# A change to a kernel

A Trainium2 kernel in raw Bass. Each change is traced through the code before it is run; then its result is given, and at the end why.

## The inputs

From the reference program:

~~~python
D_MODEL = 1024
BATCH = 1
SEQ = 256
DEPTH = 4
CHUNK = 64
N_MIXERS = 3
HEAD_DIM = 64
N_HEADS = D_MODEL // HEAD_DIM
D_FF = -(-8 * D_MODEL // (3 * 256)) * 256
RMS_EPS = 1e-6
ROPE_THETA = 10000.0
RW_DECAY_LORA = max(32, int(round(1.8 * D_MODEL ** 0.5 / 32)) * 32)
RW_AAA_LORA = max(32, int(round(1.8 * D_MODEL ** 0.5 / 32)) * 32)
RW_MV_LORA = max(32, int(round(1.3 * D_MODEL ** 0.5 / 32)) * 32)
RW_GATE_LORA = max(32, int(round(0.6 * D_MODEL ** 0.8 / 32)) * 32)
RW_GN_EPS = HEAD_DIM * 1e-5
SB_QBLOCK = 128
DS_TOPK_MAX = 256
DS_IDX_HEADS = 8
DS_IDX_DIM = 64
DS_QBLOCK = CHUNK
DS_IN_WIDTH = 3 * D_MODEL + DS_IDX_HEADS * DS_IDX_DIM + DS_IDX_DIM + DS_IDX_HEADS
N_RWKV = (DEPTH + 2) // 3
N_SB = (DEPTH + 1) // 3
N_DSA = DEPTH // 3
DEPTH_2 = 2
GRID_W = 64
CTX_LEN = 256
EPS = 1e-6
N_MOD = 9
D_FF_2 = 2816
CONV_A_W = 256
CONV_A_K = 3
SGU_W = 256
SGU_GROUPS = 4
SGU_GROUP_W = SGU_W // SGU_GROUPS
CHUNK_2 = 128
DA_HEADS = 4
DA_HEAD_DIM = 64
CONF_W = 256
def setup_inputs(seed=0):
    out = dict(first_inputs(seed))
    for name, value in second_inputs(seed + 1).items():
        if name != "x":
            out[name + "_2"] = value
    return out
def setup_inputs(seed=0):
    import zlib
    import numpy as np
    out = dict(_drawn_inputs(seed))
    spreads = {}
    factors = {'norm_mix': 3.098,
     'norm_ffn': 3.861,
     'rw_w1': 8.0,
     'rw_w2': 8.0,
     'rw_a0': 3.478,
     'rw_v0': 8.0,
     'rw_v1': 3.573,
     'rw_v2': 3.525,
     'rw_k_k': 5.325,
     'rw_k_a': 3.224,
     'rw_ln_w': 7.197,
     'rw_ln_b': 7.513,
     'ds_q_norm': 8.0,
     'ds_k_norm': 8.0,
     'norm_g_2': 4.588,
     'sgu_b_2': 56.1,
     'lam_p_2': 3.077,
     'subln_g_2': 200.0,
     'conf_db_2': 64.0,
     'conf_ln_g_2': 200.0,
     'conf_ln_b_2': 200.0,
     'final_g_2': 23.686}
    for name, (base, spread) in spreads.items():
        noise = np.random.default_rng([zlib.crc32(name.encode()), seed]).standard_normal(out[name].shape)
        drawn = base * np.exp(spread * noise) if base else spread * noise
        out[name] = jnp.asarray(drawn.astype(out[name].dtype))
    for name, factor in factors.items():
        out[name] = (out[name] * factor).astype(out[name].dtype)
    return out
~~~

## The kernel

This version passes the check below. Parts that the changes do not touch are left out, as marked.

~~~python
from contextlib import ExitStack, contextmanager
import numpy as np
import concourse.bass as bass
import concourse.mybir as mybir
F32 = mybir.dt.float32
F32R = mybir.dt.float32r
ACT = mybir.ActivationFunctionType
ALU = mybir.AluOpType
AX_X = mybir.AxisListType.X
P = 128
S = 256
TT = S // P
D = 1024
C = D // P
# ... lines 15 to 20 left out
NCH = S // CHUNK
# ... lines 22 to 30 left out
RING = 4
# ... lines 32 to 57 left out
    def after(self, eng, sem, n=1):
        have = self.at(eng, sem) + n
        self.start(eng, sem, have)
        if (sem, name_of(eng)) in self.turns:
            i, per = self.turns[sem, name_of(eng)]
            assert have > 0
            return i * per + have
        return have if have > 0 else None
# ... lines 66 to 72 left out
        for sem, k in per.items():
# ... lines 74 to 93 left out
    return Projection(name, C, [(w, 0, 0, 1, 0, operand)], by_chunk=True)
def pair(name, w_a, col_a, kc_a, w_b, col_b, kc_b, n_out, operand_a, operand_b):
    return Projection(name, n_out // P, [(w_a, col_a, 0, kc_a, 0, operand_a), (w_b, col_b, 0, kc_b, 1, operand_b)])
def constants():
# ... lines 98 to 131 left out
    for lv in range(6):
        b = 2 ** lv
        parts[f"upper{lv}"] = ((j // b) % 2 == 0) & (i // b == j // b + 1)
        parts[f"lower{lv}"] = ((i // b) % 2 == 0) & (j // b == i // b + 1)
# ... lines 136 to 162 left out
def build(nc, a, out, CONST_AT):
# ... lines 164 to 167 left out
    ADA_GROUPS = N_MOD * D // ADA_N
    ADA_FIRST = ADA_GROUPS - 4 * NCH
    ADA_SETS = 3
    with ExitStack() as ctx:
# ... lines 172 to 178 left out
        def sem(name):
            return ctx.enter_context(nc.semaphore(name))
# ... lines 181 to 206 left out
        W = []
# ... lines 208 to 237 left out
        after, repeat = counts.after, counts.repeat
# ... lines 239 to 260 left out
        ada_landed = [sem(f"ada_landed{i}") for i in range((ADA_SETS - 1) * RING)]
        hi_ready = sem("hi_ready")
        lo_ready = sem("lo_ready")
        panels_done = sem("panels_done")
        bank_free = sem("bank_free")
        operand_ready = sem("operand_ready")
        consts_set = sem("consts_set")
        vec_turned = sem("vec_turned")
        vec_ready = sem("vec_ready")
        x_turned = sem("x_turned")
        x_ready = sem("x_ready")
        squares_ready = sem("squares_ready")
        partial_squares = sem("partial_squares")
        last_square = sem("last_square")
        scaled_taken = sem("scaled_taken")
        gate_ready = sem("gate_ready")
        sums_ready = sem("sums_ready")
        std_ready = sem("std_ready")
        silu_ready = sem("silu_ready")
        hidden_ready = sem("hidden_ready")
        dve_step = sem("dve_step")
        act_step = sem("act_step")
        out_landed = sem("out_landed")
        head_in = sem("head_in")
        head_sums = sem("head_sums")
        head_taken = sem("head_taken")
        root_ready = sem("root_ready")
        lora_in = sem("lora_in")
        lora_mid = sem("lora_mid")
        lora_act = sem("lora_act")
        lora_out = sem("lora_out")
        lora_taken = sem("lora_taken")
        ada_rows = sem("ada_rows")
        ada_turned = sem("ada_turned")
        ada_ready = sem("ada_ready")
        direct_used = sem("direct_used")
        exp_ready = sem("exp_ready")
        decay_ready = sem("decay_ready")
        scan_in = sem("scan_in")
        gram_ready = sem("gram_ready")
        turned_ready = sem("turned_ready")
        turned_taken = sem("turned_taken")
        gram_taken = sem("gram_taken")
        inv_half = sem("inv_half")
        inv_half_taken = sem("inv_half_taken")
        inv_off = sem("inv_off")
        inv_taken = sem("inv_taken")
        rhs_ready = sem("rhs_ready")
        rhs_taken = sem("rhs_taken")
        sol_ready = sem("sol_ready")
        sol_taken = sem("sol_taken")
        chunk_out = sem("chunk_out")
# ... lines 313 to 318 stand in the diff
        exps_ready = sem("exps_ready")
        later_in = sem("later_in")
        later_ready = sem("later_ready")
        logit_ready = sem("logit_ready")
        att_ready = sem("att_ready")
        heads_out = sem("heads_out")
        heads_taken = sem("heads_taken")
        idx_ready = sem("idx_ready")
        idx_act = sem("idx_act")
        ds_squared = sem("ds_squared")
        ds_sums = sem("ds_sums")
        ds_roots = sem("ds_roots")
        idx_taken = sem("idx_taken")
        att_turned = sem("att_turned")
        att_turned_taken = sem("att_turned_taken")
        small_landed = sem("small_landed")
        small_ready = sem("small_ready")
        h_ready = sem("h_ready")
        hi_part = sem("hi_part")
        turn_in = sem("turn_in")
        turned_out = sem("turned_out")
        out_ready = sem("out_ready")
        ctx_landed = sem("ctx_landed")
        cond_ready = sem("cond_ready")
        lam_in = sem("lam_in")
        lam_sums = sem("lam_sums")
        lam_exp = sem("lam_exp")
        sgu_free = sem("sgu_free")
        sgu_landed = sem("sgu_landed")
        sgu_turned = sem("sgu_turned")
        sgu_copied = sem("sgu_copied")
        sgu_out = sem("sgu_out")
        glu_ready = sem("glu_ready")
        conf_ready = sem("conf_ready")
        conf_act = sem("conf_act")
        merged_step = sem("merged_step")
        da_scores = sem("da_scores")
        da_max = sem("da_max")
        da_exp = sem("da_exp")
        da_mix = sem("da_mix")
        da_turned = sem("da_turned")
        da_copied = sem("da_copied")
        da_out = sem("da_out")
        da_stored = sem("da_stored")
        da_sums = sem("da_sums")
        da_squared = sem("da_squared")
        da_banks = sem("da_banks")
        counts.start(nc.sync, lo_ready, -RING)
        counts.start(nc.tensor, bank_free, -RING)
        counts.start(nc.scalar, merged_step, -2)
        AH_v, AL_v = v3(AH, AW), v3(AL)
        A = (AH_v[:, :, 0:S], AL_v)
# ... lines 371 to 447 left out
        def steps_of(eng, g, per, step, peel=False, last_straight=False):
            full = g.steps // g.body
            first = 1 if peel or any(counts.at(eng, x) < 0 for x in per) else 0
            last = full - (1 if last_straight else 0)
            for s in range(first * g.body):
                step(s, s % g.body)
            if last - first > 1:
                with repeat(eng, last - first, per) as i:
                    for j in range(g.body):
                        step((i + first) * g.body + j, j)
                begin = last * g.body
# ... lines 459 to 495 left out
        def sp_panels(sp, name):
# ... lines 497 to 499 left out
            def step(s, j):
                for k in range(g.pps):
                    slot = (g.p0 + j * g.pps + k) % RING
                    if behind_direct and isinstance(s, int) and s * g.pps + k < RING:
                        last = int(order[at - 1].name[3:]) * ADA_GROUPS * RING + RING * (ADA_GROUPS - ADA_SETS)
                        sp.wait_ge(direct_used, last + s * g.pps + k + 1)
# ... lines 506 to 511 left out
        def pool_panels(pool, name):
            g = G[name]
            def step(s, j):
                for k, (_, _, _, nk, _, _) in enumerate(g.panels):
# ... lines 516 to 518 left out
                    pool.tensor_tensor(wlo[slot][:, 0:n], raw[slot][:, 0:n], whi[slot][:, 0:n],
                                                   ALU.subtract).then_inc(lo_ready, 1)
# ... lines 521 to 590 left out
        def dve_prepare(dve, host, s):
# ... lines 592 to 598 left out
            if (host, s) in FILL_AT:
# ... lines 600 to 604 left out
                def low(c):
                    dve.wait_ge(hi_part, after(dve, hi_part))
                    dve.scalar_tensor_tensor(u.lo(c), HALF_H[c % 2], u.shift(c), u.hi(c), ALU.add,
                                             ALU.subtract).then_inc(operand_ready, 1)
# ... lines 609 to 642 left out
        def dve_low_parts(dve, name, until):
            only_squares = FFN[name].gain is None
            for c in range(low_made[0], min(until, C - 1) if only_squares else until):
                dve.wait_ge(hi_part, after(dve, hi_part))
                if not only_squares:
                    dve.tensor_tensor(AL_v[:, c, :], SCALED, AH_v[:, c, 0:S], ALU.subtract).then_inc(operand_ready, 1)
# ... lines 649 to 655 left out
        def dve_shift_columns(dve, name):
# ... lines 657 to 662 left out
            dve.tensor_tensor(AH_v[:, :, S + 1:S + 2], m, AH_v[:, :, S:S + 1], ALU.subtract)
# ... lines 664 to 760 left out
        def take_copy(dve, dst, scale=None):
            def take(s, j, banks):
                o = dst[:, bass.ds(s * S, S)]
                if scale is None:
                    dve.tensor_copy(o, banks[0][:, 0:S]).then_inc(bank_free, 1)
                else:
                    dve.tensor_scalar(o, banks[0][:, 0:S], scale, None, ALU.mult).then_inc(bank_free, 1)
            return take
        def take_tokens(dve, dst):
            def take(s, j, banks):
                for tt in range(TT):
                    dve.tensor_copy(dst[:, tt, bass.ds(s * S, S)], banks[tt][:, 0:S]).then_inc(bank_free, 1)
            return take
        def take_residual(dve, x, gate=None):
            def take(s, j, banks):
                o = x[:, bass.ds(s * S, S)]
                if gate is None:
                    dve.tensor_tensor(o, o, banks[0][:, 0:S], ALU.add).then_inc(bank_free, 1)
                else:
                    dve.scalar_tensor_tensor(o, banks[0][:, 0:S], gate[:, bass.ds(s, 1)], o,
                                                          ALU.mult, ALU.add).then_inc(bank_free, 1)
            return take
        def split(dve, src, dst=None):
# ... lines 784 to 788 left out
            dve.tensor_tensor(lo[:, 0:n], src, hi[:, 0:n], ALU.subtract).then_inc(operand_ready, 1)
# ... lines 790 to 809 left out
        def dve_norm(dve, x, gain, h, shift=None, to_operand=True):
# ... lines 811 to 813 left out
            def rest(c):
# ... lines 815 to 817 left out
                if shift:
                    op = dve.scalar_tensor_tensor(AL[:, o], h[:, o], shift(c), AH_v[:, c, 0:S], ALU.add, ALU.subtract)
                else:
                    op = dve.tensor_tensor(AL[:, o], h[:, o], AH_v[:, c, 0:S], ALU.subtract)
# ... lines 822 to 891 left out
        def dve_ffn_explicit(dve, name):
            hidden = bank[5][:, 0:S]
            def take(s, j, banks):
                dve.wait_ge(silu_ready, after(dve, silu_ready))
                o = bass.ds(s * S, S)
                dve.tensor_tensor(hidden, silu[j % 2][:, :], banks[1][:, 0:S], ALU.mult).then_inc(bank_free, 2)
# ... lines 898 to 900 left out
                dve.tensor_tensor(HL[:, o], hidden, HH[:, o], ALU.subtract).then_inc(hidden_ready, 1)
# ... lines 902 to 904 left out
        def dve_ffn(dve, name):
# ... lines 906 to 917 left out
            def step(s, j):
                banks = [bank[(g.t0 + j * g.tiles + t) % RING] for t in range(g.tiles)]
                b = j % 2
                dve.wait_ge(panels_done, after(dve, panels_done))
                if f.shift is not None:
                    dve.tensor_reduce(offset[:, b:b + 1], banks[0][:, S:S + 2], AX_X, ALU.add)
                dve.tensor_tensor(bank[6][:, b * S:(b + 1) * S], banks[0][:, 0:S], RSTD[:, :], ALU.mult).then_inc(gate_ready, 1)
                dve.wait_ge(panels_done, after(dve, panels_done))
                if f.shift is not None:
                    dve.tensor_reduce(offset[:, 2:3], banks[1][:, S:S + 2], AX_X, ALU.add)
                dve.tensor_tensor(up, banks[1][:, 0:S], RSTD[:, :], ALU.mult).then_inc(bank_free, 2)
                dve.wait_ge(bank_free, after(dve, bank_free, 2))
                dve.wait_ge(silu_ready, after(dve, silu_ready))
                if f.shift is None:
                    op = dve.tensor_tensor(hidden, up, silu[b][:, :], ALU.mult)
                else:
                    op = dve.scalar_tensor_tensor(hidden, up, offset[:, 2:3], silu[b][:, :], ALU.add, ALU.mult)
                op.then_inc(dve_step, 1)
                dve.wait_ge(dve_step, after(dve, dve_step))
                o = bass.ds(s * S, S)
                dve.tensor_copy(HH[:, o], hidden).then_inc(dve_step, 1)
                dve.wait_ge(dve_step, after(dve, dve_step))
                dve.tensor_tensor(HL[:, o], hidden, HH[:, o], ALU.subtract).then_inc(hidden_ready, 1)
                dve.wait_ge(hidden_ready, after(dve, hidden_ready))
            counts.start(dve, bank_free, g.t0)
            steps_of(dve, g, {panels_done: 4, gate_ready: 0, silu_ready: 2, bank_free: 4, dve_step: 4, hidden_ready: 2}, step)
            dve.wait_ge(bank_free, tiles_of(f"{name}.up"))
        def pe_heads(pe, mat, src, chunks=C, first=4, ready=head_in):
            pe.wait_ge(ready, after(pe, ready))
            for c in range(chunks):
                mm = pe.matmul(bank[first + c // 2][:, (c % 2) * S:(c % 2 + 1) * S], mat, src[:, c * S:(c + 1) * S],
                               start=True, stop=True)
                if c % 2 or c == chunks - 1:
                    mm.then_inc(head_sums, 1)
        def dve_heads(dve, take, chunks=C, first=4):
            for c in range(0, chunks, 2):
                dve.wait_ge(head_sums, after(dve, head_sums))
                n = min(2, chunks - c) * S
                op = take(slice(c * S, c * S + n), bank[first + c // 2][:, 0:n])
            return op
        def act_inverse_root(act, t):
            act.activation(t, t, ACT.Ln).then_inc(act_step, 1)
            act.wait_ge(act_step, after(act, act_step))
            act.activation(t, t, ACT.Exp, scale=-0.5).then_inc(root_ready, 1)
        offset = sb("offset", 4)
        log_probe = sb("log_probe", 1)
        LAM = sb("LAM", 8)
        RW_H, RW_D, RW_XA, RW_XB, RW_R, RW_K, RW_A, RW_CUM, RW_G = W[0], W[1], W[2], CTX, W[3], W[4], W[6], W[7], W[8]
        RW_T, KEPT = W[8], LAM
        RW_Q, RW_P, RW_B, RW_Y, RW_BONUS = W[3], W[0], W[1], W[4], W[2]
        lora_wa, lora_g, lora_gv = silu[0], silu[1], hid
        WEND = sb("WEND", C * NCH)
        Q4 = 512
        GPQ = [CTX[:, k * 2 * Q4:(k + 1) * 2 * Q4].rearrange("p (c k t) -> p c k t", k=2, t=DH) for k in range(2)]
        PQ = front[:, :].rearrange("p (w n) -> p w n", w=4)[:, 0:4:3, :]
        BC = sb("BC", 2 * C * S, at=w_at[6])[:, :].rearrange("p (c n s t) -> p c n s t", n=NCH, s=2, t=CHUNK)
        work = [sb(f"scan{k}", Q4, at=l_at + k * Q4 * 4) for k in range(7)]
        IY, IX, IT, LOFF, RHS, TBC1, STATE = (t[:, :] for t in work)
        L_, VS, TBC = W[1][:, 0:Q4], [W[1][:, k * Q4:(k + 1) * Q4] for k in (1, 2)], [W[1][:, 3 * Q4:4 * Q4], TBC1]
        PAST = const("past")
        KK_MIN = 1e-24
        HALF = [slice(h * Q4 // 2, (h + 1) * Q4 // 2) for h in range(2)]
        INV_BANKS = [(bank[0], bank[3], bank[2]), (bank[1], bank[6], bank[4])]
        GRAM_BANKS = [(bank[5], bank[2]), (bank[6], bank[4])]
# ... lines 982 to 988 stand in the diff
        cond = sb("cond", C * 32)
        ada_tok = sb("ada_tok", ADA_N, at=a_at + C * AW * 4)
        both = [sb(f"both{l}", N_MOD * C * 2) for l in range(D2)]
        def rw_values(layer):
            return VF if layer == 0 else W[5]
        def lora_parts(layer):
            parts = [("w", RW_XB, lw1, L_W), ("a", RW_XB, la1, L_A)]
            if layer:
                parts.append(("v", RW_XA, lv1, L_V))
            return parts + [("g", RW_XB, lg1, L_G)]
        def sp_lora(sp, j):
            for t, w, n in ((lw1, "rw_w1", L_W), (la1, "rw_a1", L_A), (lg1, "rw_g1", L_G)):
                sp.dma_start(t[:, :].rearrange("p (c m) -> p c m", m=n),
                                            a[w][j].rearrange("(c p) m -> p c m", p=P)).then_inc(lora_landed, 16)
            sp.dma_start(lwa2[0:64, :], a["rw_w2"][j]).then_inc(lora_landed, 16)
            sp.dma_start(lwa2[64:128, :], a["rw_a2"][j]).then_inc(lora_landed, 16)
            sp.dma_start(lg2[:, :], a["rw_g2"][j][0:P, :]).then_inc(lora_landed, 16)
            sp.dma_start(lgv2[0:32, :], a["rw_g2"][j][P:L_G, :]).then_inc(lora_landed, 16)
            if j:
                sp.dma_start(lv1[:, :].rearrange("p (c m) -> p c m", m=L_V),
                                            a["rw_v1"][j - 1].rearrange("(c p) m -> p c m", p=P)).then_inc(lora_landed, 16)
                sp.dma_start(lgv2[32:64, :], a["rw_v2"][j - 1]).then_inc(lora_landed, 16)
        def pe_lora(pe, part, first=False):
            pe_lora_in(pe, part, first)
            pe_lora_out(pe, part)
        def pe_lora_in(pe, part, first=False):
            name, x, w1, n = part
            pe.wait_ge(lora_in, after(pe, lora_in))
            if not first:
                pe.wait_ge(lora_taken, after(pe, lora_taken, 4))
            base = {"w": 0, "a": 64, "v": 32, "g": 0}[name]
            m = min(n, P)
            w3 = w1[:, :].rearrange("p (c m) -> p c m", m=n)
            for c in range(C):
                mm = pe.matmul(bank[4][base:base + m, 0:S], w3[:, c, 0:m], x[:, c * S:(c + 1) * S],
                               start=c == 0, stop=c == C - 1)
            if n > P:
                for c in range(C):
                    mm = pe.matmul(bank[5][0:n - P, 0:S], w3[:, c, P:n], x[:, c * S:(c + 1) * S],
                                   start=c == 0, stop=c == C - 1)
            mm.then_inc(lora_mid, 1)
        def lora_banks(name):
            return bank[1:4] if name == "g" else bank[4:8]
        def pe_lora_out(pe, part, act_known=False):
            name = part[0]
            banks = lora_banks(name)
            if not act_known:
                pe.wait_ge(lora_act, after(pe, lora_act))
            for t in range(C):
                if t >= len(banks):
                    pe.wait_ge(lora_taken, after(pe, lora_taken))
                o, cols = banks[t % len(banks)][:, 0:S], slice(t * P, (t + 1) * P)
# ... lines 1041 to 1066 left out
        def act_lora_out(act, part, j):
            name = part[0]
            dst = {"w": RW_CUM, "a": RW_A, "v": RW_XA, "g": RW_G}[name]
            banks = lora_banks(name)
            for t in range(C):
                act.wait_ge(lora_out, after(act, lora_out))
                o, i = dst[:, t * S:(t + 1) * S], banks[t % len(banks)][:, 0:S]
# ... lines 1074 to 1126 left out
        def dve_entry(dve, layer):
# ... lines 1128 to 1137 left out
            for i in range(C + 2):
# ... lines 1139 to 1143 left out
                if 1 <= i <= C:
# ... lines 1145 to 1147 left out
                    dve.tensor_tensor(RW_D[:, o + 1:o + S], rw_h(c)[:, 0:S - 1], RW_H[:, o + 1:o + S],
                                      ALU.subtract).then_inc(dve_step, 1)
# ... lines 1150 to 1154 left out
                if i >= 2:
                    c = i - 2
                    dve.wait_ge(hi_part, after(dve, hi_part))
                    dve.tensor_tensor(AL_v[:, c, :], rw_mixed(c), AH_v[:, c, 0:S], ALU.subtract).then_inc(operand_ready, 1)
# ... lines 1159 to 1165 left out
        def act_rwkv(act, layer):
# ... lines 1167 to 1206 left out
            for ch in range(NCH):
# ... lines 1208 to 1214 left out
                for lv in range(1, 6):
                    for h, banks in zip(HALF, INV_BANKS):
                        act.wait_ge(inv_half, after(act, inv_half))
                        o, i = IT[:, h], banks[0][:, h]
                        if lv == 5:
                            o, i = blocks(o, lv, 1), blocks(i, lv, 1)
                        act.activation(o, i, ACT.Copy).then_inc(inv_half_taken, 1)
                    if lv == 2:
                        act.wait_ge(rhs_ready, after(act, rhs_ready))
                        act.activation(RHS, bank[5][:, :], ACT.Copy).then_inc(rhs_taken, 1)
                    if ch == 1 and lv < 5:
                        if lv == 1:
                            act.wait_ge(bonus_gated, after(act, bonus_gated))
                        for c in (2 * lv - 2, 2 * lv - 1):
                            cs = slice(c * S, (c + 1) * S)
                            op = act.activation(RW_G[:, cs], RW_G[:, cs], ACT.Copy, scale=vec("rw_ln_w", layer // 3, c))
                        if lv == 4:
                            op.then_inc(gate_scaled, 1)
                for h, banks in zip(HALF, INV_BANKS):
                    act.wait_ge(sol_ready, after(act, sol_ready))
                    for s, r in enumerate((slice(0, DH), slice(DH, P))):
                        act.activation(VS[s][r, h], banks[0][r, h], ACT.Copy, scale=-1.0).then_inc(sol_taken, 1)
                act_ada_rows(act, ADA_BANK, 4)
                for k, h in enumerate(HALF):
# ... lines 1239 to 1305 left out
        def blocks(t, lv, odd):
            return t.rearrange("p (m two w) -> p m two w", two=2, w=1 << lv)[:, :, odd, :]
        def pe_scan(pe, layer):
# ... lines 1309 to 1316 left out
            def fill():
                ch, v = visits[0] // VISITS, visits[0] % VISITS
                visits[0] += 1
                if v in ADA_VISITS:
                    if ch and v == 0:
                        pe.wait_ge(ada_ready, after(pe, ada_ready))
                    n = ADA_VISITS.index(v)
                    pe_ada_half(pe, ADA_FIRST + RING * ch + n // 2, n % 2, ADA_BANK)
                elif v == VISITS - 1:
                    pe_ada_turn(pe, ADA_BANK, 4)
            pe.wait_ge(scan_in, after(pe, scan_in))
            pe.wait_ge(ada_ready, after(pe, ada_ready))
            for ch in range(NCH):
# ... lines 1330 to 1333 left out
                last = ch == NCH - 1
# ... lines 1335 to 1338 left out
                def crossed(o, stat, mov, c):
                    for r, x in zip(SIDES, SIDES[::-1]):
                        mm = pe.matmul(sq(o, c, x), stat(c, r), mov(c, r), start=True, stop=True)
                    return mm
                def of(t):
                    return lambda c, r: tok(t, c, r)
                def eye(c, r):
                    return const("ident")[r, r]
                def keys(c, r):
                    return BC[r, c, ch].rearrange("p s t -> p (s t)")
                def queries(c, r):
                    return PQ[r, :, c * S + ch * CHUNK:c * S + (ch + 1) * CHUNK]
                def b_of(c, r):
                    return BC[r, c, ch, SIDES.index(r), :]
                for c in range(C):
                    mm = straight(bank[0], of(RW_P), b_of, c)
                    turn = crossed(bank[1], of(V), eye, c)
                for c in range(C // 2, C):
                    mm = crossed(bank[3], of(RW_P), b_of, c)
                mm.then_inc(gram_ready, 1)
                turn.then_inc(turned_ready, 1)
                if ch:
                    pe.wait_ge(y_taken, after(pe, y_taken))
                for h in range(2):
                    if ch:
                        pe.wait_ge(state_ready, after(pe, state_ready))
                    if ch and h:
                        pe.wait_ge(y_taken, after(pe, y_taken))
                    for c, r in halves[h]:
                        mm = pe.matmul(GRAM_BANKS[h][SIDES.index(r)][:, c % 4 * P:(c % 4 + 1) * P], keys(c, r), queries(c, r),
                                       start=True, stop=True)
                    mm.then_inc(gram_ready, 1)
                pe.wait_ge(turned_taken, after(pe, turned_taken))
                pe.wait_ge(gram_taken, after(pe, gram_taken))
                if not last:
                    for c, r in heads:
                        mm = pe.matmul(bank[1 - SIDES.index(r)][:, c * DH:(c + 1) * DH], keys(c, r), eye(c, r), start=True, stop=True)
                    mm.then_inc(turned_ready, 1)
                fill()
                for lv in range(1, 6):
                    fill()
                    pe.wait_ge(inv_taken, after(pe, inv_taken, 2))
                    if lv == 1 and not last:
                        pe.wait_ge(turned_taken, after(pe, turned_taken))
                    for k in range(C // 2):
                        for h, c in enumerate((k, k + C // 2)):
                            for r in SIDES:
                                o, y = sq(INV_BANKS[h][0], c, other(r) if h else r), sq(IY, c, r)
                                if lv == 5:
                                    o, y = blocks(o, lv, 1), blocks(y, lv, 1)
                                mm = pe.matmul(o, sq(LOFF, c, r), y, start=True, stop=True)
                    mm.then_inc(inv_half, 2)
                    fill()
                    fill()
# ... lines 1393 to 1398 stand in the diff
                            mm = pe.matmul(blocks(sq(INV_BANKS[h][1], c, r), lv, 1), sq(IX, c, x), blocks(sq(IT, c, x), lv, 1),
                                           start=True, stop=True)
                        return mm
                    def grow_x(h, c):
                        for r in SIDES:
# ... lines 1404 to 1426 stand in the diff
                        mm.then_inc(side_done, 1)
                    if lv == 2:
                        if ch:
                            pe.wait_ge(side_done, after(pe, side_done))
                        for c, r in heads:
                            x, s = other(r), SIDES.index(r)
                            mm = pe.matmul(sq(bank[5], c, r), GPQ[s][x, c, 0, :], sq(VS[s], c, x), start=not ch and c == 0, stop=c == C - 1)
                        mm.then_inc(rhs_ready, 1)
                pe.wait_ge(rhs_taken, after(pe, rhs_taken))
                for h in range(2):
                    fill()
                    pe.wait_ge(inv_taken, after(pe, inv_taken))
                    for c, r in halves[h]:
                        mm = pe.matmul(sq(INV_BANKS[h][0], c, r), sq(IY, c, r), sq(RHS, c, r), start=True, stop=True)
                    mm.then_inc(sol_ready, 1)
                firsts, lasts = (0, C // 2), (C // 2 - 1, C - 1)
                if ch:
                    for h in range(2):
                        for c, r in halves[h]:
                            mm = pe.matmul(sq(OUT_BANKS[h], c, r), sq(STATE, c, r), tok(RW_Q, c, r), start=c in firsts, stop=False)
                        mm.then_inc(side_done, 1)
                for h in range(2):
                    fill()
                    if ch:
                        pe.wait_ge(side_done, after(pe, side_done))
                    pe.wait_ge(sol_taken, after(pe, sol_taken, 2))
                    for c, r in halves[h]:
                        s = SIDES.index(r)
                        mm = pe.matmul(sq(OUT_BANKS[h], c, r), VS[s][:, c * DH:(c + 1) * DH], GPQ[s][:, c, 1, :],
                                       start=not ch and c in firsts, stop=c in lasts)
                    if not last:
                        for c, r in halves[h]:
                            s = SIDES.index(r)
                            mm = pe.matmul(sq(STATE_BANKS[h], c, r), TBC[s][:, c * DH:(c + 1) * DH], VS[s][:, c * DH:(c + 1) * DH],
                                           start=True, stop=True)
                    mm.then_inc(chunk_out, 1)
                fill()
            assert visits[0] == NCH * VISITS
            pe.wait_ge(ada_ready, after(pe, ada_ready))
        def pe_rwkv(pe, layer):
            parts = lora_parts(layer)
            pe_entry(pe, layer)
            if layer == 0:
                pe_small_tables(pe)
            pe.wait_ge(lora_landed, after(pe, lora_landed, 16 * (9 if layer else 7)))
            pe_lora(pe, parts[0], first=True)
            pe_panels(pe, f"rw{layer}.k")
            pe_lora(pe, parts[1])
            tile = pe_panels(pe, f"rw{layer}.v", by_hand=True)
            if layer:
                pe_lora_in(pe, parts[2])
            tile(0)
# ... lines 1479 to 1499 left out
            pe.wait_ge(centre_made, after(pe, centre_made))
            for p in range(4):
                if p % 2 == 0:
                    pe.wait_ge(head_in, after(pe, head_in))
                for c in range(2):
                    cs = slice((2 * p + c) * S, (2 * p + c + 1) * S)
                    mm = pe.matmul(CENTRED[p][:, c * S:(c + 1) * S], CENTRE[:, :], RW_Y[:, cs], start=True, stop=True)
                mm.then_inc(centred, 1)
            for p in range(4):
                pe.wait_ge(centre_squares, after(pe, centre_squares))
                for c in range(2):
                    cs = slice((2 * p + c) * S, (2 * p + c + 1) * S)
                    mm = pe.matmul(SPREAD[p][:, c * S:(c + 1) * S], const("headones"), RW_B[:, cs], start=True, stop=True)
                mm.then_inc(spread_ready, 1)
            pe.wait_ge(centred_taken, after(pe, centred_taken, 4))
            pe_first_tiles(pe, f"rw{layer}.out", FIRST_TILES)
            tile = pe_panels(pe, f"rw{layer}.out", by_hand=True, chunked=True)
            for s in range(FIRST_TILES, C):
                tile(s)
        def dve_scan(dve, layer):
            def masked(dst, src, mask):
                return dve.tensor_tensor(dst.rearrange("p (c t) -> p c t", t=DH), src.rearrange("p (c t) -> p c t", t=DH),
                                         const(mask).unsqueeze(1).to_broadcast([P, dst.shape[1] // DH, DH]), ALU.mult)
            def eye_minus(t):
                v = t.rearrange("p (c t) -> p c t", t=DH)
                return dve.scalar_tensor_tensor(v, v, -1.0, const("eye64").unsqueeze(1).to_broadcast([P, C, DH]),
                                                ALU.mult, ALU.add)
            wend = WEND[:, :].rearrange("p (c n) -> p c n", n=NCH)
            for ch in range(NCH):
                dve.wait_ge(gram_ready, after(dve, gram_ready))
                masked(L_, bank[0][:, :], "below")
                for h, b in zip(HALF, (bank[0], bank[3])):
                    op = masked(IX[:, h], b[:, h], "lower0")
                op.then_inc(gram_taken, 1)
                dve.wait_ge(gram_taken, after(dve, gram_taken))
                eye_minus(IX)
                for h in range(2):
                    dve.wait_ge(gram_ready, after(dve, gram_ready))
                    for s, r in enumerate((slice(0, DH), slice(DH, P))):
                        g = GRAM_BANKS[h][s][r, :].rearrange("p (c k t) -> p c k t", k=2, t=DH)[:, :, 0, :]
                        y = IY[r, HALF[h]].rearrange("p (c t) -> p c t", t=DH)
                        op = dve.tensor_tensor(y, g, const("upper0")[r, :].unsqueeze(1).to_broadcast([DH, C // 2, DH]), ALU.mult)
                op.then_inc(dve_step, 1)
                dve.wait_ge(dve_step, after(dve, dve_step))
                eye_minus(IY)
                for h in HALF:
                    masked(LOFF[:, h], L_[:, h], "lower1").then_inc(inv_taken, 1)
                for h in range(2):
                    for s in range(2):
                        g = GRAM_BANKS[h][s][:, :].rearrange("p (c t) -> p c t", t=P)
                        o = GPQ[s][:, h * C // 2:(h + 1) * C // 2].rearrange("p c k t -> p c (k t)")
                        dve.tensor_tensor(o, g, PAST.unsqueeze(1).to_broadcast([P, C // 2, P]), ALU.mult).then_inc(gram_taken, 1)
# ... lines 1552 to 1567 stand in the diff
                        for c in (2 * lv - 2, 2 * lv - 1):
                            cs = slice(c * S, (c + 1) * S)
                            op = dve.scalar_tensor_tensor(RW_BONUS[:, cs], RW_BONUS[:, cs], vec("rw_ln_b", layer // 3, c),
                                                          RW_G[:, cs], ALU.add, ALU.mult)
                        if lv == 4:
                            op.then_inc(bonus_gated, 1)
                            dve.wait_ge(bonus_gated, after(dve, bonus_gated))
                    elif ch == 0:
                        dve.scalar_tensor_tensor(CENTRE[:, :], const("headones"), -1.0 / DH, const("ident"),
                                                 ALU.mult, ALU.add).then_inc(centre_made, 1)
                for k, h in enumerate(HALF):
                    dve.wait_ge(chunk_out, after(dve, chunk_out))
                    cs = slice(k * C // 2, (k + 1) * C // 2)
                    if ch == NCH - 1:
                        continue
                    src = STATE_BANKS[k][:, h]
                    if ch:
                        dve.tensor_tensor(STATE[:, h], STATE[:, h], src, ALU.add).then_inc(dve_step, 1)
                        dve.wait_ge(dve_step, after(dve, dve_step))
                        src = STATE[:, h]
                    dve.tensor_tensor(STATE[:, h].rearrange("p (c t) -> p c t", t=DH), src.rearrange("p (c t) -> p c t", t=DH),
                                      wend[:, cs, ch:ch + 1].to_broadcast([P, C // 2, DH]), ALU.mult).then_inc(state_ready, 1)
                    dve.wait_ge(state_ready, after(dve, state_ready))
            dve.wait_ge(head_in, after(dve, head_in, 2))
        def dve_rwkv(dve, layer):
            j = layer // 3
            V = rw_values(layer)
            dve_entry(dve, layer)
            def mixed(k, dst):
                for c in range(C):
                    cs = slice(c * S, (c + 1) * S)
                    op = dve.scalar_tensor_tensor(dst[:, cs], RW_D[:, cs], vec("rw_mix", 6 * j + k, c), RW_H[:, cs],
                                                  ALU.mult, ALU.add)
                return op
            mixed(3, RW_XB).then_inc(lora_in, 1)
            dve.wait_ge(lora_in, after(dve, lora_in))
            mixed(1, RW_XA).then_inc(dve_step, 1)
            dve.wait_ge(dve_step, after(dve, dve_step))
            if layer == 0:
                dve_small_tables(dve)
            dve_take_r(dve, layer)
            split(dve, RW_XA)
            dve.wait_ge(lora_mid, after(dve, lora_mid))
            mixed(4, RW_XB).then_inc(lora_in, 1)
            dve.wait_ge(lora_in, after(dve, lora_in))
            op = mixed(2, RW_XA)
            if layer:
                op.then_inc(lora_in, 1)
                dve.wait_ge(lora_in, after(dve, lora_in))
            else:
                op.then_inc(dve_step, 1)
                dve.wait_ge(dve_step, after(dve, dve_step))
# ... lines 1620 to 1627 left out
            def blended_value(s, j, banks):
                o, first, ps = V[:, s * S:(s + 1) * S], VF[:, s * S:(s + 1) * S], banks[0][:, 0:S]
                dve.tensor_tensor(o, first, ps, ALU.subtract).then_inc(dve_step, 1)
# ... lines 1631 to 1691 left out
            def low(p):
                dve.wait_ge(hi_part, after(dve, hi_part))
                dve.tensor_tensor(OUTL[:, pairs[p]], SPREAD[p][:, :], OUTH[:, pairs[p]], ALU.subtract).then_inc(operand_ready, 2)
# ... lines 1695 to 1809 left out
        def dve_sb(dve, layer):
# ... lines 1811 to 1813 left out
            def masked(hd):
                b = hd % 4
                dve.wait_ge(exps_ready, after(dve, exps_ready))
                ps = bank[SB_BANK[b]][:, 0:SB_N]
                dve.scalar_tensor_tensor(SB_SP[b], ps, 0.0, SB_SP[b], ALU.max, ALU.add).then_inc(dve_step, 1)
                dve.wait_ge(dve_step, after(dve, dve_step))
                dve.tensor_tensor(SB_MASKED[b], SB_SP[b], const("earlier"), ALU.mult).then_inc(later_in, 1)
                dve.tensor_tensor(SB_LOG[hd % 8], ps, SB_SP[b], ALU.subtract).then_inc(dve_step, 1)
                dve.wait_ge(dve_step, after(dve, dve_step))
                dve.wait_ge(later_in, after(dve, later_in))
            def logits(hd):
                dve.wait_ge(later_ready, after(dve, later_ready))
                o = SB_LOG[hd % 8]
                dve.tensor_tensor(o, o, bank[6 + hd % 2][:, 0:SB_N], ALU.subtract).then_inc(logit_ready, 1)
# ... lines 1828 to 1831 left out
            def store(pair_):
# ... lines 1833 to 1837 left out
                dve.tensor_tensor(OUTL[:, cs], bank[c % 2][:, 0:S], OUTH[:, cs], ALU.subtract).then_inc(operand_ready, 1)
# ... lines 1839 to 1842 left out
            for st in range(G["sb.v"].steps):
                tile(st)
                if st == 1:
                    for hd in pairs[0]:
                        masked(hd)
            for g, pair_ in enumerate(pairs):
                for hd in pair_:
                    logits(hd)
                if g + 1 < len(pairs):
                    for hd in pairs[g + 1]:
                        masked(hd)
# ... lines 1854 to 2035 left out
        def dve_ds(dve, layer):
            dve_norm(dve, X, lambda c: vec("norm_mix", layer, c), W[0])
            def take_angles(dst, sine, gain=None, squared=False):
                def take(st, j, banks):
                    ps, cs = banks[0][:, 0:S], slice(st * S, (st + 1) * S)
# ... lines 2041 to 2166 left out
            def store(hd):
# ... lines 2168 to 2172 left out
                dve.tensor_tensor(OUTL[:, cs], bank[c % 2][:, 0:S], OUTH[:, cs], ALU.subtract).then_inc(operand_ready, 1)
# ... lines 2174 to 2323 left out
        def dve_lambda_out(dve, l):
            dve.wait_ge(lam_exp, after(dve, lam_exp))
            dve.tensor_tensor(LAM[:, 4:5], LAM[:, 1:2], LAM[:, 0:1], ALU.subtract).then_inc(dve_step, 1)
# ... lines 2327 to 2561 left out
        def pe_mix(pe, l, s):
# ... lines 2563 to 2603 left out
            score_at, _, turn_at, output_at, last = unit_steps(s)
            for n, b in enumerate(MERGE_ORDER[0:3]):
                tile = pe_panels(pe, f"{pre}.{b}out", by_hand=True)
                for st in range(C):
# ... lines 2608 to 2620 left out
                    if i == last + 1:
# ... lines 2622 to 2631 left out
        def act_mix(act, l, s):
# ... lines 2633 to 2676 left out
            score_at, _, turn_at, output_at, last = unit_steps(s)
            for n, b in enumerate(MERGE_ORDER[0:3]):
                tile = gated(b, by_hand=True)
                for st in range(C):
# ... lines 2681 to 2690 left out
                    if i == last:
                        act.wait_ge(da_stored, after(act, da_stored, NU))
                        act.activation(W[6][:, 0:4 * S], DO, ACT.Square).then_inc(da_squared, 1)
                    if i == last + 1:
# ... lines 2695 to 2708 left out
        def take_angles(dve, dst, sine):
            def take(st, j, banks):
                ps, cs = banks[0][:, 0:S], slice(st * S, (st + 1) * S)
# ... lines 2712 to 2714 left out
        def dve_mix(dve, l, s):
# ... lines 2716 to 2760 left out
            def take_ab(st, j, banks):
                o = AB[:, st * S:(st + 1) * S]
                if st in (4, 5):
                    dve.wait_ge(bank_free, ab.t0 + st - 1)
                    dve.tensor_tensor(o, banks[0][:, 0:S], cg[:, (st - 4) * S:(st - 3) * S], ALU.mult).then_inc(bank_free, 1)
                else:
                    dve.tensor_copy(o, banks[0][:, 0:S]).then_inc(bank_free, 1)
# ... lines 2768 to 2779 left out
            def conv_a():
# ... lines 2781 to 2784 left out
                for i, o, w in zip(ins, outs, taps):
# ... lines 2786 to 2788 left out
                for i, o, w in zip(ins, outs, taps):
# ... lines 2790 to 2792 left out
                for i, o, w in zip(ins, outs, taps):
# ... lines 2794 to 2804 left out
            def gated_unit():
                dve.wait_ge(sgu_out, after(dve, sgu_out))
                hi, lo = branch_parts("b")
                for k in range(2):
# ... lines 2809 to 2817 left out
                    op = dve.tensor_tensor(lo[:, k, :], ps, hi[:, k, :], ALU.subtract)
# ... lines 2819 to 2850 left out
            def merged(b, by_hand=False):
                def take(st, j, banks):
                    dve.wait_ge(silu_ready, after(dve, silu_ready))
                    o = MERGED[:, st * S:(st + 1) * S] if isinstance(st, int) else MERGED[:, bass.ds(st * S, S)]
                    v = banks[0][:, 0:S]
# ... lines 2856 to 2868 left out
            def take_last(st, j, banks):
# ... lines 2870 to 2872 left out
                dve.scalar_tensor_tensor(gated, silu[j % 2][:, :], 1.0, banks[0][:, 0:S], ALU.add, ALU.mult).then_inc(bank_free, 2)
# ... lines 2874 to 2878 left out
                dve.scalar_tensor_tensor(OUTL[:, cs], total, 0.5, OUTH[:, cs], ALU.mult, ALU.subtract).then_inc(operand_ready, 1)
                dve.wait_ge(operand_ready, after(dve, operand_ready))
            maxima, mix, store = dve_diff(dve, s)
            score_at, mix_at, _, output_at, last = unit_steps(s)
            out_hi, out_lo = branch_parts("c")
            for n, b in enumerate(MERGE_ORDER[0:3]):
                tile = merged(b, by_hand=True)
                for st in range(C):
# ... lines 2887 to 2906 left out
                    if i == last + 2:
                        for k in range(2):
# ... lines 2909 to 2916 left out
                            op = dve.tensor_tensor(out_lo[:, cs], p3, out_hi[:, cs], ALU.subtract)
# ... lines 2918 to 3068 left out
~~~

## The check

Each version is built for the chip and then run in the instruction-level simulator with its race detector on. The run must end, and the outputs must be finite and agree with the reference within bounds. A version can fail by a data race, a semaphore race, a deadlock, NaN or inf, wrong values, a read of memory that it has not written, or a refusal by the build. The simulator fills memory that was never written with NaN and refuses most reads of bytes that still belong to an earlier tile.

## Change 1, to the kernel above

~~~diff
--- before.py
+++ after.py
@@ -313,6 +313,7 @@
         state_ready = sem("state_ready")
         y_taken = sem("y_taken")
         side_done = sem("side_done")
+        x_taken = sem("x_taken")
         z_ready = sem("z_ready")
         ds_z_ready = sem("ds_z_ready")
         att_raw = sem("att_raw")
@@ -982,7 +983,7 @@
         OUT_BANKS, STATE_BANKS = (bank[5], bank[4]), (bank[2], bank[6])
         ADA_BANK = bank[7]
         VISITS = 1 + 5 * 4 + 4 + 1
-        ADA_VISITS = (0, 4, 8, 12, 15, 18, 20, 23)
+        ADA_VISITS = (0, 3, 7, 11, 15, 19, 21, 23)
         CENTRE = sb("CENTRE", P, at=a_at)
         CENTRED, SPREAD = bank[0:4], bank[4:8]
         FIRST_TILES = 3
@@ -1393,6 +1394,8 @@
                     if lv == 1:
                         pe.wait_ge(gram_taken, after(pe, gram_taken, 4))
                     pe.wait_ge(inv_half_taken, after(pe, inv_half_taken, 2))
+                    if lv > 1:
+                        pe.wait_ge(x_taken, after(pe, x_taken))
                     def grow_y(h, c):
                         for r in SIDES:
                             x = other(r) if h else r
@@ -1404,23 +1407,15 @@
                             mm = pe.matmul(blocks(sq(INV_BANKS[h][2], c, r), lv, 0), sq(IT, c, r), blocks(sq(IX, c, r), lv, 0),
                                            start=True, stop=True)
                         return mm
+                    for k in range(C // 2):
+                        grow_y(0, k)
+                        mm = grow_y(1, k + C // 2)
+                    mm.then_inc(inv_off, 1)
+                    fill()
                     if lv < 5:
-                        for k in range(C // 2):
-                            grow_y(1, k + C // 2)
-                            mm = grow_x(0, k)
-                        for k in range(C // 2):
-                            mm = grow_y(0, k)
+                        for c in range(C):
+                            mm = grow_x(c // (C // 2), c)
                         mm.then_inc(inv_off, 1)
-                        fill()
-                        for k in range(C // 2):
-                            mm = grow_x(1, k + C // 2)
-                        mm.then_inc(inv_off, 1)
-                    else:
-                        for k in range(C // 2):
-                            grow_y(0, k)
-                            mm = grow_y(1, k + C // 2)
-                        mm.then_inc(inv_off, 2)
-                        fill()
                     if lv == 1 and ch:
                         for c, r in heads:
                             mm = pe.matmul(sq(bank[5], c, r), tok(RW_P, c, r), sq(STATE, c, r), start=c == 0, stop=False)
@@ -1552,16 +1547,22 @@
                 dve.wait_ge(inv_taken, after(dve, inv_taken, 2))
                 dve.wait_ge(gram_taken, after(dve, gram_taken, 4))
                 for lv in range(1, 6):
+                    if lv < 5:
+                        dve.wait_ge(inv_half, after(dve, inv_half, 2))
+                        masked(LOFF, L_, f"lower{lv + 1}")
+                    dve.wait_ge(inv_off, after(dve, inv_off))
                     for h, banks in zip(HALF, INV_BANKS):
+                        y, dy = blocks(IY[:, h], lv, 1), blocks(banks[1][:, h], lv, 1)
+                        op = dve.tensor_tensor(y, y, dy, ALU.subtract)
+                    op.then_inc(inv_taken, 2)
+                    if lv < 5:
                         dve.wait_ge(inv_off, after(dve, inv_off))
-                        y, dy = blocks(IY[:, h], lv, 1), blocks(banks[1][:, h], lv, 1)
-                        last = dve.tensor_tensor(y, y, dy, ALU.subtract)
-                        if lv < 5:
+                        for h, banks in zip(HALF, INV_BANKS):
                             x, dx = blocks(IX[:, h], lv, 0), blocks(banks[2][:, h], lv, 0)
-                            dve.tensor_tensor(x, x, dx, ALU.subtract)
-                            last = masked(LOFF[:, h], L_[:, h], f"lower{lv + 1}")
-                        last.then_inc(inv_taken, 1)
-                        dve.wait_ge(inv_taken, after(dve, inv_taken))
+                            op = dve.tensor_tensor(x, x, dx, ALU.subtract)
+                        op.then_inc(x_taken, 1)
+                        dve.wait_ge(x_taken, after(dve, x_taken))
+                    dve.wait_ge(inv_taken, after(dve, inv_taken, 2))
                     if ch == 0 and lv < 5:
                         if lv == 1:
                             dve.wait_ge(lora_taken, after(dve, lora_taken, 8))
~~~

### Trace

1. The diff, hunk by hunk.
 - Hunk 1 adds the semaphore `x_taken`.
 - Hunk 2 moves `ADA_VISITS` to (0, 3, 7, 11, 15, 19, 21, 23), which places the writes into `ADA_BANK` (bank 7).
 - Hunk 3 makes PE wait on `x_taken` for levels 2 to 5.
 - Hunk 4 issues all `grow_y` products (banks 3 and 6), then `inv_off` +1, a `fill()`, then for lv < 5 all `grow_x` products (banks 2 and 4) and another `inv_off` +1.
 - Hunk 5, on DVE: a new wait on `inv_half` and a full-width write of `LOFF` at lv < 5. Then come the IY subtraction with `inv_taken` +2, the IX subtraction with `x_taken` +1, and the closing waits.

2. Visits. The calls of `fill()` per chunk are 1 before the levels, then per level 1 + 2 + 1 = 4, so 20. After that 2 (solution), 2 (output) and 1 final give 26 = `VISITS`. The moved `fill()` is still one per level, so `assert visits[0] == NCH * VISITS` holds. The eight ADA visits are increasing and below 25, with the turn at 25 as before. The last two halves straddle positions 21 and 23; position 23 was the last one before too. `act_ada_rows` stands after `sol_ready` on ACT, in the same relation to visit 23 as before. The body of `pe_ada_half` is left out.

3. Counts of `inv_off` in one chunk. PE increments 2 at each of lv 1 to 4 and 1 at lv 5, which is 9. DVE waits once for IY at every level and once more for lv < 5, which is 9. The values agree in every chunk.

4. Counts of `x_taken`. DVE adds 1 at lv 1 to 4; PE waits at lv 2 to 5, four times. PE at lv 2 needs 1, which comes from DVE's lv 1. DVE's own `after(dve, x_taken)` follows the same increments. No cycle arises: for its lv 1 `x_taken` DVE needs only PE's lv 1 `inv_half` and `inv_off`.

5. Counts of `inv_taken`. The opening masks give 2, and five levels of 2 give 10, so 12. PE waits 2 at each of five levels and 1 for each half of the solution, also 12. At the next level PE needs both the new IY and the new `LOFF`. `LOFF` is written earlier on DVE than the increment-bearing subtraction, and the Trainium skill describes the VectorE queue as strict FIFO with engine-attached increments firing on completion, so the read after the write is covered.

6. PSUM overlap. DVE reads banks 3 and 6 for IY after the first `inv_off`, while PE may be writing banks 2 and 4 for X. These are different banks, and the operand IX of `grow_x` is not touched by the IY subtraction. IX is written after the second `inv_off`, when both `grow_y` and `grow_x` have read it. PE's next `grow_y` reads the new IX after the `x_taken` wait. Bank 2 at lv 1 stays behind `gram_taken` 4. `IT` is rewritten by ACT only after the next level's `inv_half`, which PE issues behind `grow_x`. These places close.

7. New write of `LOFF`. Who still reads it? PE reads it in `pe.matmul(o, sq(LOFF, c, r), y, ...)`, ending in `mm.then_inc(inv_half, 2)`. DVE guards the rewrite with `dve.wait_ge(inv_half, after(dve, inv_half, 2))`. For ch 0:
 - lv 1: PE brings the semaphore to 2, DVE waits for 2.
 - lv 2: 4 and 4.
 - lv 4: 8 and 8.
 - lv 5: PE brings it to 10. DVE's wait is inside `if lv < 5`, so DVE's count stays at 8.

8. Does something bring DVE's count to 10 before ch 1? `after` computes `have = self.at(eng, sem) + n` and records it per engine. The printed DVE scan has no other use of `inv_half` and no `counts.start` for it; the scan is a plain `for ch in range(NCH)` with NCH = 256/64 = 4. So in ch 1:
 - lv 1: DVE waits for 8 + 2 = 10, already reached by lv 5 of ch 0. PE's lv 1 read in ch 1 brings 12.
 - lv 2: DVE waits for 12, which is PE's lv 1, one level early.
 - lv 4: DVE waits for 16, which is PE's lv 3.
 In ch 3 DVE's lv 1 waits for 26, while PE's own lv 1 of that chunk brings 32.

9. Is the ch 1, lv 1 rewrite ordered by another wait? Before it DVE issues the two `lower1` masks of `LOFF` with `inv_taken`, then four GPQ masks with `gram_taken`, and waits on its own `inv_taken` and `gram_taken`. Those are DVE's own increments. The `gram_ready` waits before them are met by PE matmuls that precede lv 1. PE's lv 1 products begin only after `inv_taken`, so they follow the `lower1` mask, and nothing makes DVE wait for their end. `masked(LOFF, L_, "lower2")` writes all 512 columns while PE may be reading, or has yet to read, the `lower1` content. PE additionally has a `fill()` and the `turned_taken` wait in front of those reads, so the write may even land first. In the removed code the rewrite stood behind `inv_off`, which PE increments after the `LOFF` products; that protection went with the move.

10. Could ACT's path order it? ACT waits on `inv_half` and writes IT, raising `inv_half_taken`, which only PE awaits. DVE sees none of it before the rewrite. At later levels of ch 1 the previous level's `inv_taken` and `inv_off` order only the previous level's reads, so the same gap recurs at each level.

11. Other outcomes. The waits are too weak rather than too strong, so no deadlock follows from them. The wait value of 10 is reached by one producer's monotone increments, so it is not a semaphore race. Wrong values are possible as well, since the level's mask may be replaced before the products, but the unordered pair exists on every schedule from ch 1, lv 1, and the race detector is on. The forecast is a data race on `LOFF` between DVE's write and PE's matmul read in the second chunk, first layer.

Verdict before the run: it fails with a data race (chance of passing: 4 in 100).

### Result

The version failed with a data race.

~~~text
RaceCondition: Single-core race (core 0)
WRITE(scan3_114) without proper synchronization with prior op READ(scan3_114) which is PE instruction #1178, but this WRITE is only synchronized with PE instructions through #1157.
Prior Instruction I-11971 :  PE Matmult wait:S[turned_taken]>=4 out=[dt.float32@bank0_set:[[512, 64], [1, 64]]] in=[dt.float32@scan0_111_set:[[512, 64], [1, 64]], dt.float32@scan3_114_set:[[512, 64], [1, 64]]] start_tensor_calc=True stop_tensor_calc=True tile_size=(64, 64) tile_position=(0, 0) 
Current Instruction I-34277 : DVE TensorTensor wait:S[inv_half]>=10 out=[dt.float32@scan3_114_set:[[512, 128], [1, 512]]] in=[dt.float32@front_84_set+2048:[[8192, 128], [1, 512]], dt.float32@cst_74_set+2432:[[3328, 128], [0, 8], [1, 64]]] op=AluOpType.mult 
~~~

## Trying a fix

Steps 7 to 9 found it: `scan3_114` is `LOFF`, DVE waits `inv_half` at 10, and PE's read #1178 lies beyond #1157. The repair can count level 5's two increments; waiting at every level does so and keeps the early mask.

~~~diff
--- before.py
+++ after.py
@@ -1548,6 +1548,6 @@
                 dve.wait_ge(gram_taken, after(dve, gram_taken, 4))
                 for lv in range(1, 6):
+                    dve.wait_ge(inv_half, after(dve, inv_half, 2))
                     if lv < 5:
-                        dve.wait_ge(inv_half, after(dve, inv_half, 2))
                         masked(LOFF, L_, f"lower{lv + 1}")
                     dve.wait_ge(inv_off, after(dve, inv_off))
~~~

DVE now counts 10 per chunk, as PE does, so the first `lower2` write of chunk 1 waits for 12, the end of that level's `LOFF` reads. The level 5 wait cannot deadlock, because PE raises `inv_half` before the `inv_off` that DVE awaits anyway. The counts of `inv_off`, `inv_taken` and `x_taken` stay balanced. The remaining risk is a fault hidden behind this one, most likely in the moved ADA visits, whose helper bodies are left out. Chance of passing: 91 in 100.

The patched version passed the check.

The pass confirms, in the simulator only since the patched version was not run on a chip, that counting `inv_half` at level 5 closes the race. It cures the fault. The added wait holds nothing back, since DVE's level 5 `inv_off` wait already comes after those products. The early mask and the rest of the change stay. The moved ADA visits and `x_taken` were not tested alone, so neither is proven by itself.

## Why change 1 failed

The deciding rule comes from the code: `after` adds to a count kept per engine, so a skipped wait leaves every later target short. Before the change, each next mask was written behind `inv_off`, which PE raises after the level's `LOFF` products. The Trainium skill's architecture page calls unsynchronised access by independent engines a real hazard, so a chip could multiply by the wrong mask (not run).

The trace in hindsight. The forecast was right, and by the reported cause. Steps 7 and 8 decided it, and step 9 named the write and the read that collided. Recounted, the later figures of step 8 also hold: 12 and 16 in chunk 1, then 26 against 32 in chunk 3. Step 2 left the body of `pe_ada_half` open, and step 8 relied on the left-out body of `at`; the printed 10 agrees with its count. The patched version keeps the change's `ADA_VISITS`, `x_taken` and `inv_off` scheme, and its pass bears out the closings in steps 2 to 6 for the simulator.

To carry over. When a change puts a wait whose target comes from a per-engine running count under a condition, total the producer's increments and the consumer's waits over one full outer trip, then compute the first target of the second trip. If the consumer counts less, the wait can pass on stale increments, and the access behind it races unless something else orders it.
